# Reworked opening of the diffusion block: modulation rows turned by transposes and a reduction, identity loaded earlier, and a reordered pipeline across the tensor, scalar and vector engines

A Trainium2 kernel in raw Bass, reviewed for correctness before it was run.

## The reference

~~~python
import math
import jax
import jax.numpy as jnp
from jax import lax
import numpy as np
D_MODEL = 1024
BATCH = 1
SEQ = 256
DEPTH = 2
GRID_W = 64
CTX_LEN = 256
QBLK = 128
EPS = 1e-6
NEG_INF = -1e30
ROPE_DIM = 64
ROPE_BASE = 10000.0
N_MOD = 9
FFN_DIM = 2816
FFN_RES = 0.5
N_BRANCH = 3
DIFF_D = 64
DIFF_HEADS = D_MODEL // (2 * DIFF_D)
DIFF_V = 2 * DIFF_D
WIN_HEAD_DIM = 64
WIN_Q_HEADS = D_MODEL // WIN_HEAD_DIM
WIN_KV_HEADS = WIN_Q_HEADS // 4
WIN_GROUP = WIN_Q_HEADS // WIN_KV_HEADS
WINDOW = 128
WIN_SCALE = WIN_HEAD_DIM ** -0.5
MLA_HEADS = D_MODEL // 128
MLA_Q_RANK = 384
MLA_KV_RANK = 256
MLA_NOPE = 128
MLA_ROPE = ROPE_DIM
MLA_V = 128
MLA_SCALE = (MLA_NOPE + MLA_ROPE) ** -0.5
MIX_SPLITS = (
    DIFF_HEADS * 2 * DIFF_D,
    DIFF_HEADS * 2 * DIFF_D,
    DIFF_HEADS * DIFF_V,
    WIN_Q_HEADS * WIN_HEAD_DIM,
    WIN_KV_HEADS * WIN_HEAD_DIM,
    WIN_KV_HEADS * WIN_HEAD_DIM,
    MLA_Q_RANK,
    MLA_KV_RANK,
    MLA_ROPE,
    N_BRANCH * D_MODEL,
)
MIX_IN = sum(MIX_SPLITS)
MIX_CUTS = tuple(int(v) for v in np.cumsum(MIX_SPLITS)[:-1])
kernel_name = 'hybrid_diffusion_parallel_branch_block'
def rms_norm(x, g):
    xf = x.astype(jnp.float32)
    y = xf * lax.rsqrt(jnp.mean(xf * xf, axis=-1, keepdims=True) + EPS)
    return (y * g.astype(jnp.float32)).astype(x.dtype)
def modulate(x, shift, scale):
    return x * (1 + scale) + shift
def swiglu(x, w_in, w_out):
    a, b = jnp.split(x @ w_in, 2, axis=-1)
    return (jax.nn.silu(a) * b) @ w_out
def ffn_sublayer(t, shift, scale, gate, g_pre, g_post, w_in, w_out):
    y = swiglu(modulate(rms_norm(t, g_pre), shift, scale), w_in, w_out)
    return t + FFN_RES * gate * rms_norm(y, g_post)
def axial_rope_tables(n):
    rows = n // GRID_W
    row = jnp.repeat(jnp.arange(rows), GRID_W).astype(jnp.float32)
    col = jnp.tile(jnp.arange(GRID_W), rows).astype(jnp.float32)
    quarter = ROPE_DIM // 4
    inv_freq = 1.0 / (ROPE_BASE ** (jnp.arange(quarter, dtype=jnp.float32) / quarter))
    ang_r = row[:, None] * inv_freq
    ang_c = col[:, None] * inv_freq
    return (jnp.cos(ang_r), jnp.sin(ang_r), jnp.cos(ang_c), jnp.sin(ang_c))
def apply_rope2d(x, tabs):
    cr, sr, cc, sc = (t.reshape((1, t.shape[0]) + (1,) * (x.ndim - 3) + (t.shape[1],)) for t in tabs)
    xf = x.astype(jnp.float32)
    r1, r2, c1, c2 = jnp.split(xf, 4, axis=-1)
    out = jnp.concatenate([r1 * cr - r2 * sr, r2 * cr + r1 * sr,
                           c1 * cc - c2 * sc, c2 * cc + c1 * sc], axis=-1)
    return out.astype(x.dtype)
def maybe_rope(t, tabs):
    return t if tabs is None else apply_rope2d(t, tabs)
def project(hm, w_in):
    return jnp.split(hm @ w_in, MIX_CUTS, axis=-1)
def mixer_kv(parts, kv_norm_g, w_ukv, tabs):
    B, N = parts[0].shape[:2]
    a_k = maybe_rope(parts[1].reshape(B, N, DIFF_HEADS, 2, DIFF_D), tabs)
    a_v = parts[2].reshape(B, N, DIFF_HEADS, DIFF_V)
    b_k = maybe_rope(parts[4].reshape(B, N, WIN_KV_HEADS, WIN_HEAD_DIM), tabs)
    b_v = parts[5].reshape(B, N, WIN_KV_HEADS, WIN_HEAD_DIM)
    kv = (rms_norm(parts[7], kv_norm_g) @ w_ukv).reshape(B, N, MLA_HEADS, MLA_NOPE + MLA_V)
    c_kr = maybe_rope(parts[8], tabs)
    return (a_k, a_v, b_k, b_v, kv[..., :MLA_NOPE], c_kr, kv[..., MLA_NOPE:])
def mixer_q(parts, q_norm_g, w_uq, tabs):
    B, N = parts[0].shape[:2]
    a_q = maybe_rope(parts[0].reshape(B, N, DIFF_HEADS, 2, DIFF_D), tabs)
    b_q = maybe_rope(parts[3].reshape(B, N, WIN_KV_HEADS, WIN_GROUP, WIN_HEAD_DIM), tabs)
    q = (rms_norm(parts[6], q_norm_g) @ w_uq).reshape(B, N, MLA_HEADS, MLA_NOPE + MLA_ROPE)
    return (a_q, b_q, q[..., :MLA_NOPE], maybe_rope(q[..., MLA_NOPE:], tabs))
def diff_attend(q, k, v, lam):
    s = jnp.einsum('bqhnd,bkhnd->bhnqk', q, k, preferred_element_type=jnp.float32) / math.sqrt(DIFF_D)
    p = jax.nn.softmax(s, axis=-1)
    a = p[:, :, 0] - lam * p[:, :, 1]
    return jnp.einsum('bhqk,bkhe->bqhe', a.astype(v.dtype), v)
def sink_attend(q, segments, sink):
    B, Q = q.shape[:2]
    scores = []
    for k, v, mask in segments:
        s = jnp.einsum('bqhgd,bkhd->bhgqk', q, k, preferred_element_type=jnp.float32) * WIN_SCALE
        scores.append(s if mask is None else jnp.where(mask, s, NEG_INF))
    sink_col = jnp.broadcast_to(sink.astype(jnp.float32).reshape(1, WIN_KV_HEADS, WIN_GROUP, 1, 1),
                                (B, WIN_KV_HEADS, WIN_GROUP, Q, 1))
    p = jax.nn.softmax(jnp.concatenate(scores + [sink_col], axis=-1), axis=-1)
    outs = []
    start = 0
    for k, v, _ in segments:
        n = k.shape[1]
        outs.append(jnp.einsum('bhgqk,bkhd->bqhgd', p[..., start:start + n].astype(v.dtype), v))
        start += n
    return sum(outs[1:], outs[0])
def mla_attend(q_nope, q_rope, k_nope, k_rope, v):
    s = (jnp.einsum('bqhd,bkhd->bhqk', q_nope, k_nope, preferred_element_type=jnp.float32)
         + jnp.einsum('bqhr,bkr->bhqk', q_rope, k_rope, preferred_element_type=jnp.float32)) * MLA_SCALE
    p = jax.nn.softmax(s, axis=-1)
    return jnp.einsum('bhqk,bkhd->bqhd', p.astype(v.dtype), v)
def sweep_query_blocks(attend, qs, extra=()):
    S = qs[0].shape[1]
    nblk = S // QBLK
    blocks = tuple(jnp.moveaxis(q.reshape((q.shape[0], nblk, QBLK) + q.shape[2:]), 1, 0) for q in qs)
    out = lax.map(lambda xs: attend(*xs), blocks + tuple(extra))
    out = jnp.moveaxis(out, 0, 1)
    return out.reshape((out.shape[0], S) + out.shape[3:])
def band_blocks(t):
    B, S = t.shape[:2]
    nblk = S // QBLK
    tp = jnp.pad(t, [(0, 0), (QBLK, QBLK)] + [(0, 0)] * (t.ndim - 2))
    tp = tp.reshape((B, nblk + 2, QBLK) + t.shape[2:])
    band = jnp.concatenate([tp[:, :-2], tp[:, 1:-1], tp[:, 2:]], axis=2)
    return jnp.moveaxis(band, 1, 0)
def mix_latent(q, kv_lat, kv_ctx, lam, sink, band_mask, key_valid):
    a_q, b_q, c_qn, c_qr = q
    a_k, a_v, b_k, b_v, c_kn, c_kr, c_v = kv_lat
    ca_k, ca_v, cb_k, cb_v, cc_kn, cc_kr, cc_v = kv_ctx
    cat = lambda u, w: jnp.concatenate([u, w], axis=1)
    ka, va = cat(a_k, ca_k), cat(a_v, ca_v)
    ya = sweep_query_blocks(lambda qb: diff_attend(qb, ka, va, lam), (a_q,))
    yb = sweep_query_blocks(
        lambda qb, kb, vb, kvd: sink_attend(qb, ((kb, vb, band_mask & kvd[None, :]), (cb_k, cb_v, None)), sink),
        (b_q,), (band_blocks(b_k), band_blocks(b_v), key_valid))
    kn, kr, vc = cat(c_kn, cc_kn), cat(c_kr, cc_kr), cat(c_v, cc_v)
    yc = sweep_query_blocks(lambda qn, qr: mla_attend(qn, qr, kn, kr, vc), (c_qn, c_qr))
    return ya, yb, yc
def mix_context(q, kv_ctx, lam, sink):
    a_q, b_q, c_qn, c_qr = q
    a_k, a_v, b_k, b_v, c_kn, c_kr, c_v = kv_ctx
    ya = diff_attend(a_q, a_k, a_v, lam)
    yb = sink_attend(b_q, ((b_k, b_v, None),), sink)
    yc = mla_attend(c_qn, c_qr, c_kn, c_kr, c_v)
    return ya, yb, yc
def merge_branches(ya, yb, yc, gates, subln_g, lambda_init, branch_w, w_out):
    B, N = ya.shape[:2]
    ya = (rms_norm(ya, subln_g) * (1.0 - lambda_init)).reshape(B, N, DIFF_HEADS * DIFF_V)
    yb = yb.reshape(B, N, WIN_Q_HEADS * WIN_HEAD_DIM)
    yc = yc.reshape(B, N, MLA_HEADS * MLA_V)
    ga, gb, gc = jnp.split(jax.nn.sigmoid(gates), N_BRANCH, axis=-1)
    merged = ga * (ya @ branch_w[0]) + gb * (yb @ branch_w[1]) + gc * (yc @ branch_w[2])
    return merged @ w_out
def setup_inputs(seed: int = 0) -> dict:
    key = jax.random.key(seed)
    ks = jax.random.split(key, 19)
    nrm = lambda k, shape, scale: scale * jax.random.normal(k, shape, jnp.float32)
    return {
        'x': nrm(ks[0], (BATCH, SEQ, D_MODEL), 1.0),
        'c': nrm(ks[1], (BATCH, D_MODEL), 1.0),
        'ctx': nrm(ks[2], (BATCH, CTX_LEN, D_MODEL), 1.0),
        'c_ctx': nrm(ks[3], (D_MODEL,), 1.0),
        'ada_w': nrm(ks[4], (DEPTH, D_MODEL, N_MOD * D_MODEL), 0.3 * D_MODEL ** -0.5),
        'ada_b': nrm(ks[5], (DEPTH, N_MOD * D_MODEL), 0.02),
        'norm_g': 1.0 + nrm(ks[6], (DEPTH, 6, D_MODEL), 0.02),
        'ffn_w_in': nrm(ks[7], (DEPTH, 2, D_MODEL, 2 * FFN_DIM), D_MODEL ** -0.5),
        'ffn_w_out': nrm(ks[8], (DEPTH, 2, FFN_DIM, D_MODEL), FFN_DIM ** -0.5),
        'mix_w_in': nrm(ks[9], (DEPTH, D_MODEL, MIX_IN), D_MODEL ** -0.5),
        'diff_lambda': nrm(ks[10], (DEPTH, 4, DIFF_D), 0.1),
        'diff_subln_g': 1.0 + nrm(ks[11], (DEPTH, DIFF_V), 0.02),
        'win_sink': nrm(ks[12], (DEPTH, WIN_Q_HEADS), 0.5),
        'mla_q_norm_g': 1.0 + nrm(ks[13], (DEPTH, MLA_Q_RANK), 0.02),
        'mla_kv_norm_g': 1.0 + nrm(ks[14], (DEPTH, MLA_KV_RANK), 0.02),
        'mla_w_uq': nrm(ks[15], (DEPTH, MLA_Q_RANK, MLA_HEADS * (MLA_NOPE + MLA_ROPE)), MLA_Q_RANK ** -0.5),
        'mla_w_ukv': nrm(ks[16], (DEPTH, MLA_KV_RANK, MLA_HEADS * (MLA_NOPE + MLA_V)), MLA_KV_RANK ** -0.5),
        'branch_w': nrm(ks[17], (DEPTH, N_BRANCH, D_MODEL, D_MODEL), D_MODEL ** -0.5),
        'mix_w_out': nrm(ks[18], (DEPTH, D_MODEL, D_MODEL), D_MODEL ** -0.5),
    }
def reference(x, c, ctx, c_ctx, ada_w, ada_b, norm_g, ffn_w_in, ffn_w_out, mix_w_in,
              diff_lambda, diff_subln_g, win_sink, mla_q_norm_g, mla_kv_norm_g,
              mla_w_uq, mla_w_ukv, branch_w, mix_w_out):
    B, S, _ = x.shape
    tabs = axial_rope_tables(S)
    nblk = S // QBLK
    qq = jnp.arange(QBLK)[:, None]
    kk = jnp.arange(3 * QBLK)[None, :]
    band_mask = jnp.abs(kk - QBLK - qq) <= WINDOW
    kpos = jnp.arange(nblk)[:, None] * QBLK - QBLK + kk
    key_valid = (kpos >= 0) & (kpos < S)
    silu_c = jax.nn.silu(c)[:, None, :]
    silu_cc = jax.nn.silu(c_ctx)
    h = ctx
    for l in range(DEPTH):
        last = l == DEPTH - 1
        lambda_init = 0.8 - 0.6 * math.exp(-0.3 * l)
        mx = jnp.split(silu_c @ ada_w[l] + ada_b[l], N_MOD, axis=-1)
        mc = jnp.split(silu_cc @ ada_w[l] + ada_b[l], N_MOD, axis=-1)
        g = norm_g[l]
        dl = diff_lambda[l].astype(jnp.float32)
        lam = jnp.exp(jnp.sum(dl[0] * dl[1])) - jnp.exp(jnp.sum(dl[2] * dl[3])) + lambda_init
        x = ffn_sublayer(x, mx[0], mx[1], mx[2], g[0], g[1], ffn_w_in[l, 0], ffn_w_out[l, 0])
        h = ffn_sublayer(h, mc[0], mc[1], mc[2], g[0], g[1], ffn_w_in[l, 0], ffn_w_out[l, 0])
        px = project(modulate(rms_norm(x, g[2]), mx[3], mx[4]), mix_w_in[l])
        pc = project(modulate(rms_norm(h, g[2]), mc[3], mc[4]), mix_w_in[l])
        kv_x = mixer_kv(px, mla_kv_norm_g[l], mla_w_ukv[l], tabs)
        kv_c = mixer_kv(pc, mla_kv_norm_g[l], mla_w_ukv[l], None)
        q_x = mixer_q(px, mla_q_norm_g[l], mla_w_uq[l], tabs)
        ya, yb, yc = mix_latent(q_x, kv_x, kv_c, lam, win_sink[l], band_mask, key_valid)
        y = merge_branches(ya, yb, yc, px[9], diff_subln_g[l], lambda_init, branch_w[l], mix_w_out[l])
        x = x + mx[5] * rms_norm(y, g[3])
        if not last:
            q_c = mixer_q(pc, mla_q_norm_g[l], mla_w_uq[l], None)
            ca, cb, cc = mix_context(q_c, kv_c, lam, win_sink[l])
            yh = merge_branches(ca, cb, cc, pc[9], diff_subln_g[l], lambda_init, branch_w[l], mix_w_out[l])
            h = h + mc[5] * rms_norm(yh, g[3])
            h = ffn_sublayer(h, mc[6], mc[7], mc[8], g[4], g[5], ffn_w_in[l, 1], ffn_w_out[l, 1])
        x = ffn_sublayer(x, mx[6], mx[7], mx[8], g[4], g[5], ffn_w_in[l, 1], ffn_w_out[l, 1])
    return x
_drawn_inputs = setup_inputs
def setup_inputs(seed=0):
    import zlib
    import numpy as np
    out = dict(_drawn_inputs(seed))
    spreads = {}
    factors = {'norm_g': 5.389,
     'diff_lambda': 5.383,
     'diff_subln_g': 8.0,
     'win_sink': 8.0,
     'mla_q_norm_g': 8.0,
     'mla_kv_norm_g': 8.0}
    for name, (base, spread) in spreads.items():
        noise = np.random.default_rng([zlib.crc32(name.encode()), seed]).standard_normal(out[name].shape)
        drawn = base * np.exp(spread * noise) if base else spread * noise
        out[name] = jnp.asarray(drawn.astype(out[name].dtype))
    for name, factor in factors.items():
        out[name] = (out[name] * factor).astype(out[name].dtype)
    return out
~~~

## The kernel before

This version passed the check below.

Parts that the change does not touch are left out, as marked.

~~~python
import itertools
from contextlib import ExitStack
import numpy as np
import concourse.bass as bass
from concourse import mybir
F32 = mybir.dt.float32
F32R = mybir.dt.float32r
ALU = mybir.AluOpType
ACT = mybir.ActivationFunctionType
AX_X = mybir.AxisListType.X
PAGE = 2048
P = 128
D = 1024
KC = D // P
S = 256
T = 512
LAYERS = 2
FFN = 2816
FC = FFN // P
N_MOD = 9
GRID_W = 64
ROPE = 64
EPS = 1e-6
NEG = -1e30
WINDOW = 128
Q_RANK, KV_RANK = 384, 256
QC, KVC = Q_RANK // P, KV_RANK // P
HEAD_SCALE = 64 ** -0.5
MLA_SCALE = (128 + 64) ** -0.5
LN_EXP = "natural_log_exp_and_others"
SILU = "silu_and_others"
EXP_TANH = "exp_and_others"
RAW = 4
SPLIT = 2
BANKS = 2
SCORE, TURN, OUT = 2, 6, 7
TOKEN_BANKS = {("v_b", 0): [2, 3], ("v_a", 0): [4, 5, 2, 3], ("v_b", 1): [4, 5], ("v_a", 1): [2, 3, 4, 5],
               ("uv", 0): [2, 3, 4, 5, 6, 7, 4, 5]}
STAT = 6
ROWS_BANKS, MODS_BANKS = [2, 3], [4, 5]
HALF_STAT = 7
HEAD = 8
BATCHES = 2
GROUP = 1024
FIRST_ADA = 2
ADA_PAIR = 2
PAIRS = KC // ADA_PAIR
PAIR = ADA_PAIR * P
GROUPED = 32
OPENED = 2
ADA_RING = 2
# ... lines 52 to 270 left out
def build(nc, io, silu_rows, gate_rows, x_kept, out):
    plan, all_groups = make_plan()
    lambda_init = [0.8 - 0.6 * float(np.exp(-0.3 * l)) for l in range(LAYERS)]
    with ExitStack() as ctx:
        def sb(name, shape, dt=F32):
            return ctx.enter_context(nc.sbuf_tensor(name, shape, dt))
# ... lines 277 to 318 left out
        KB = 1024
# ... lines 320 to 368 left out
        ps = ctx.enter_context(nc.psum_tensor("ps", [P, 8, 512], F32))
        def sem(name):
            return ctx.enter_context(nc.semaphore(name))
        raw_loaded = [sem(f"raw_loaded{s}") for s in range(RAW)]
        shift_w_loaded = [sem(f"shift_w_loaded{s}") for s in range(PAIRS)]
        scale_w_loaded = [sem(f"scale_w_loaded{s}") for s in range(PAIRS)]
        ada_loaded = [sem(f"ada_loaded{s}") for s in range(ADA_RING)]
        x_loaded = [sem(f"x_loaded{b}") for b in range(BATCHES)]
        c_loaded = sem("c_loaded")
        biases_loaded = sem("biases_loaded")
        consts_loaded = sem("consts_loaded")
        consts_made = sem("consts_made")
        silu_c = sem("silu_c")
        silu_rows_made = sem("silu_rows_made")
        silu_rows_stored = sem("silu_rows_stored")
        c_row_loaded = sem("c_row_loaded")
        c_spread = sem("c_spread")
        hi_ready = sem("hi_ready")
        lo_ready = sem("lo_ready")
        group_used = sem("group_used")
        bank_free = [sem(f"bank_free{b}") for b in range(HEAD)]
        c_zeroed = sem("c_zeroed")
        sel_loaded = sem("sel_loaded")
        rows_made = sem("rows_made")
        rows_copied = sem("rows_copied")
        rows_turned_up = sem("rows_turned_up")
        mods_made = sem("mods_made")
        ada_dot = sem("ada_dot")
        done = {name: sem(f"{name}_done") for name in (
            "ghi", "glo", "gated", "xsq", "xsum", "sq", "acc", "stat", "inv", "x", "scaled", "xhi",
            "xlo", "rope", "m", "mhi", "mlo", "vk", "lsq", "lstat", "lln", "linv", "lvar", "lt", "lhi", "llo",
            "score", "bias", "exp", "prob", "turned", "pt", "pv", "yraw", "ysq", "yln", "yinv", "yfactor",
# ... lines 401 to 441 left out
        def sl(s):
            return slice(s * S, (s + 1) * S)
        def source(ph, i, j):
            w = io[ph.src or ph.kind][0 if ph.kind == "rows" else ph.layer]
            def pick(ap, index):
                if isinstance(index, int):
# ... lines 448 to 503 left out
        def side_start(ph):
            return ada_order.index((ph.layer, 7)) * KC
        assert ada_order == [divmod(n, N_MOD) for n in range(FIRST_ADA, LAYERS * N_MOD)]
        c_all = work[:, 0:4, :].rearrange("p c n -> p (c n)")
        products = work[:, 4:8, :].rearrange("p (s c) n -> p s (c n)", s=2)
        y_rows = work[:, 0:4, :].rearrange("p (b c) n -> p b (c n)", b=2)
        modulated = work[:, 4:8, :].rearrange("p c (h n) -> p (c h) n", n=S)
        row_sums, row_sum, row_inv = sd, nb, rc
        c_grouped = acc[:, 0:KC * GROUPED].rearrange("p (c n) -> p c n", n=GROUPED)
        sel = acc[:, KC * GROUPED:KC * GROUPED + 2]
        mod_rows = tmp[:, 1, :].rearrange("p (r n) -> p r n", n=PAIR)
        def opening_weights(n):
            pair, which = divmod(n, 2)
            w, loaded = (shift_w, shift_w_loaded) if which else (scale_w, scale_w_loaded)
            return w[:, pair, :, :], loaded[pair]
        def opened(ph, i, j):
            return ph.g == 0 and isinstance(i, int) and i == 0 and j < OPENED
        def x_rows(b, first=0, last=KC):
            return x[:, first:last, S + b * P:S + (b + 1) * P]
# ... lines 523 to 538 left out
        def newton_end(step, dve, dst, v):
            step(dve.scalar_tensor_tensor(dst, v, 1.5, dst, ALU.add, ALU.mult))
        def newton(step, dve, count, bank_, cols, width):
            dst, v = inv[:, cols], tmp[:, 0, cols]
            newton_start(dve, count, bank_, cols, width, v)
# ... lines 544 to 569 left out
        def act_attention(act, ph):
# ... lines 571 to 597 left out
            def output_high(b):
# ... lines 599 to 604 left out
                act.activation(dst, src, ACT.Copy).then_inc(done["yhi"], 1)
            def inverse(b):
                e = b % 2
                act.wait_ge(done["ysq"], base(ph, "ysq") + b + 1)
# ... lines 609 to 718 left out
        def pe_attention(pe, ph):
# ... lines 720 to 754 left out
            def turn(u, n):
# ... lines 756 to 760 left out
                for c in range(nk // P):
                    cs = slice(c * P, (c + 1) * P)
                    last = pe.transpose(ps[:, TURN, cs], prob(u)[:, n, cs], ident[:, :])
                last.then_inc(done["turned"], 1)
            def weighted(u):
# ... lines 766 to 772 left out
                for n, kc in pieces:
                        rows = slice(64 * n, 64 * n + 64) if ph.mode == "b" else slice(0, P)
                        first = {"a": b, "b": b // 4, "c": 2 * b + n}[ph.mode] * P + rows.start
                        vs = slice(first, first + rows.stop - rows.start)
                        qt = units[u][1]
                        to = n * S + qt % 2 * P if ph.mode == "c" else qt * P
# ... lines 779 to 782 left out
            def turn_output(b):
# ... lines 784 to 786 left out
                for t in range(ph.nq // P):
                    cs = slice(t * P, (t + 1) * P)
                    last = pe.transpose(ps[:, TURN, cs], yraw[:, b % 2, cs], ident[:, :])
                last.then_inc(done["yturned"], 1)
            scores(0)
# ... lines 792 to 820 left out
                for b in ended(ph, s - 6):
                    pool.wait_ge(done["yhi"], base(ph, "yhi") + b + 1)
                    pool.tensor_tensor(yalo[:, b, 0:nq], ya[:, b, 0:nq], yahi[:, b, 0:nq].bitcast(F32),
                                       ALU.subtract).then_inc(done["ylo"], 1)
                yield
        @block.sync
        def _(sp):
            sp.dma_start(cvec[:, :, :], io["cvec"]).then_inc(c_loaded, 16)
            sp.dma_start(c_row[0:1, :], io["c_rows"]).then_inc(c_row_loaded, 16)
            sp.dma_start(acc[:, KC * GROUPED:KC * GROUPED + 2], io["sel"]).then_inc(sel_loaded, 16)
            for b in range(BATCHES):
                some = slice(b * KC // BATCHES, (b + 1) * KC // BATCHES)
                sp.dma_start(x[:, some, :], io["x"][:, some, :]).then_inc(x_loaded[b], 16)
            for j in range(OPENED):
                sp.dma_start(raw[:, j, :], io["ffn_in"][0][0][j]).then_inc(raw_loaded[j], 16)
            sp.dma_start(ada_b[:, :, :, :, :], io["ada_b"]).then_inc(biases_loaded, 16)
            sp.dma_start(norm_g[:, :, :, :, :], io["norm_g"]).then_inc(biases_loaded, 16)
            for n in range(2 * PAIRS):
                w, loaded = opening_weights(n)
                sp.dma_start(w.rearrange("p c n -> p (c n)"), io["shift_w" if n % 2 else "scale_w"][n // 2])\
                    .then_inc(loaded, 16)
            sp.wait_ge(silu_rows_made, 2)
            sp.dma_start(silu_rows, c_row[0:1, :]).then_inc(silu_rows_stored, 16)
            def group_loads(ph, i):
                for j in range(ph.groups):
                    if opened(ph, i, j):
                        continue
                    g = Idx(ph.g + j, ph.groups, i)
                    wait(sp, lo_ready, g.val(1 - RAW))
                    src, n = source(ph, i, j)
                    sp.dma_start(raw[:, g.ring(RAW), 0:n], src).then_inc(raw_loaded[g.ring(RAW)], 16)
            for ph in plan:
                if ph.iters and ph.head:
                    for i in range(ph.iters):
                        group_loads(ph, i)
                elif ph.iters:
                    run(sp, ph, lambda i, ph=ph: group_loads(ph, i))
            for n in range(4):
                b, h = divmod(n, 2)
                some = slice(h * T, (h + 1) * T)
                sp.wait_ge(done["xout"], n + 1)
                sp.dma_start(out[b * P:(b + 1) * P, some], y_rows[:, b, some]).then_inc(stored, 16)
            sp.wait_ge(stored, 16 * 4)
        @block.gpsimd
        def _(pool):
            def add_square(n, number, cols):
                pool.wait_ge(done["sq"], n.val(1))
                wait(pool, done["acc"], n.val())
                pool.tensor_tensor(acc[:, cols], acc[:, cols], tmp[:, number, cols], ALU.add)\
                    .then_inc(done["acc"], 1)
            def squares_added(ph):
                for tile in range(ph.iters * ph.tiles):
# ... lines 873 to 876 left out
            def gate_as_rows(ph):
# ... lines 878 to 880 left out
                pool.dma_start(gate_rows[n:n + 1, :].rearrange("o (c p) -> p (o c)", p=P), column,
                               allow_slow_non_contiguous=True)\
                    .then_inc(gate_stored, 16)
                pool.wait_ge(gate_stored, 16 * (n + 1))
# ... lines 885 to 888 left out
            def load_ada(block):
                index = block.val()
                src = io["ada_rows"][index] if isinstance(index, int) else \
                    io["ada_rows"][bass.ds(index, 1)].rearrange("o p n -> (o p) n")
                slot = block.ring(ADA_RING)
                pool.dma_start(ada[:, slot, :], src).then_inc(ada_loaded[slot], 16)
# ... lines 895 to 911 left out
            def cosine(ph, i, j):
# ... lines 913 to 915 left out
                wait(pool, done["rope"], r.val(-1))
                pool.tensor_tensor(acc[:, r.ring(2) * S:(r.ring(2) + 1) * S],
                                   tmp[:, r.ring(2), 0:S], cos[:, :], ALU.mult).then_inc(rope_mul, 1)
            def pool_tiles(region):
                for ph in region.inside:
                    if ph.kind == "latnorm":
                        for tick in range(ticks_of(ph)):
                            yield
                    else:
                        for j in range(ph.tiles):
                            yield
                            if ph.kind == "rope":
                                cosine(ph, 0, j)
                            yield
            pool.wait_ge(shift_w_loaded[-1], 16)
            small = [(dlam, "dlam"), (subg, "subg"), (lat_g, "lat_g"), (cos, "cos"), (sin, "sin"), (ident, "ident"),
                     (mask, "mask")]
            for dst, name in small:
                pool.dma_start(dst[tuple([slice(None)] * len(dst.shape))], io[name]).then_inc(consts_loaded, 16)
            pool.dma_start(sink[:, :, :].rearrange("p l n -> p (l n)"),
                           io["sink"].to_broadcast([P, LAYERS * 16])).then_inc(consts_loaded, 16)
            for j in range(ADA_RING):
                load_ada(Idx(j, 0, 0))
            zeros = 0
            for ph in plan:
                if ph.kind == "ffn_in" and ph.vectors:
# ... lines 942 to 953 left out
                if ph.kind == "y" and not ph.overlapped:
                    if ph.fresh:
                        wait(pool, done["stat"], base(ph, "stat"))
                        wait(pool, done["rope"], base(ph, "rope"))
                        pool.memset(acc[:, :], 0.0).then_inc(acc_zero, 1)
                        zeros += 1
                        pool.wait_ge(acc_zero, zeros)
                    def body(i, ph=ph):
                        for j in range(ph.tiles):
                            add_square(Idx(base(ph, "sq") + j, ph.tiles, i), j % 2, ph.span)
                    run(pool, ph, body)
                if ph.kind == "attn" and ph.mode == "a":
                    interleave(ph, pool_attention(pool, ph), pool_tiles(ph))
                if ph.kind == "rope" and not ph.overlapped:
                    if base(ph, "rope") == 0:
                        pool.wait_ge(consts_loaded, 128)
                    def body(i, ph=ph):
                        for j in range(ph.tiles):
                            cosine(ph, i, j)
                            block = side_block(ph, i * ph.tiles + j) if ph.side else None
                            if block is not None and side_start(ph) <= block < side_start(ph) + KC - ADA_RING:
                                pool.wait_ge(ada_dot, 2 * (block + 1))
                                load_ada(Idx(block + ADA_RING, 0, 0))
                    if 0 in ph.side:
                        spread_c(ph, side_start(ph))
# ... lines 979 to 984 left out
        def _(act):
# ... lines 986 to 991 left out
            def split_hi(g):
# ... lines 993 to 996 left out
                act.activation(whi[:, g.ring(SPLIT), :], raw[:, g.ring(RAW), :], ACT.Copy).then_inc(hi_ready, 1)
            def inverse(bank, cols, width, stat, name="stat"):
                nonlocal steps
                dst = inv[:, cols]
# ... lines 1001 to 1015 left out
            def act_tile(ph, i, j):
# ... lines 1017 to 1028 left out
                if ph.kind == "rope":
# ... lines 1030 to 1032 left out
                    if tk == T:
                        last = act.activation(rope_dst(ph, i, j, slice(S, T)), out[:, S:T], ACT.Copy, scale=ph.scale)
                    last.then_inc(free, 1)
                elif ph.dst == "lat":
                    c = ph.first + j
                    if c == 0:
                        act.wait_ge(done["made"], base(ph, "made"))
                        act.activation(ident_r[:, :], ident[:, :], ACT.Copy)
                        act.activation(mask_r[:, :, :], mask[:, :, :], ACT.Copy).then_inc(mask_rounded, 1)
                    act.activation(lsq[:, c, 0:tk], out, ACT.Square).then_inc(done["lsq"], 1)
                    act.activation(lat[:, c, 0:tk], out, ACT.Copy).then_inc(free, 1)
# ... lines 1044 to 1089 left out
            def output_tile(ph, i, j):
                n, c = bank(ph, i, j), ph.first + i * ph.tiles + j
                act.wait_ge(group_used, last_group(ph, i, j).val(1))
                wait(act, done["acc"], Idx(base(ph, "sq") + j, ph.tiles, i).val(-1))
                act.activation(tmp[:, j % 2, ph.span], ps[:, n.ring(BANKS), ph.span], ACT.Square)\
                   .then_inc(done["sq"], 1)
# ... lines 1096 to 1131 left out
            def rows_high(ph, pair):
                name = "xmd" if pair % 2 else "xma"
                act.wait_ge(done[name], base(ph, name) + 2 * (pair // 2) + 2)
                some = slice(2 * pair, 2 * pair + 2)
                act.activation(xhi[:, some, 0:S], modulated[:, some, :], ACT.Copy).then_inc(done["xhi"], 2)
            def act_row_norm(ph):
# ... lines 1138 to 1164 left out
            def square(ph, b):
                act.wait_ge(done["x"], base(ph, "x") + b + 1)
                act.activation(squares[:, 4 * b:4 * b + 4, :], batch(x, ph, b), ACT.Square).then_inc(done["xsq"], 1)
            def normed_high(ph, c):
                l, sub = ph.pre
                act.wait_ge(done["scaled"], base(ph, "scaled") + c + 1)
                for s in streams(ph.span):
                    last = act.activation(xhi[:, c, sl(s)], work[:, c, sl(s)], ACT.Identity,
                                          bias=mods[:, l, 3 * sub, c, s:s + 1])
                last.then_inc(done["xhi"], 1)
            def act_norm(ph):
                inverse(HALF_STAT, ph.span, D, base(ph, "stat") + 1)
                yield
                yield
# ... lines 1179 to 1181 left out
                yield
                inverse(HALF_STAT, ph.span, D, base(ph, "stat") + 2)
                yield
                yield
                for c in range(0, KC, 2):
                    normed_high(ph, c)
                    normed_high(ph, c + 1)
                    yield
            def rows_copy(n):
                act.wait_ge(rows_made, n + 1)
                wait(act, rows_turned_up, n - 1)
                act.activation(mod_rows[:, n % 2, :], ps[:, ROWS_BANKS[n % 2], 0:PAIR], ACT.Copy)\
                   .then_inc(rows_copied, 1)
            def act_opening(ph):
                for b in range(BATCHES):
                    act.wait_ge(x_loaded[b], 16)
                    act.activation(batch(opening_squares, ph, b), batch(x, ph, b), ACT.Square)\
                       .then_inc(done["xsq"], 1)
                for j in range(OPENED):
                    split_hi(Idx(j, 0, 0))
                rows_copy(0)
                inverse(STAT, ph.span, D, 1)
                rows_copy(1)
                for pair in range(PAIRS):
                    for c in (2 * pair, 2 * pair + 1):
                        act.wait_ge(mods_made, 2 * pair + 2)
                        normed_high(ph, c)
                    if pair + 1 < PAIRS:
                        rows_copy(2 * pair + 2)
                        rows_copy(2 * pair + 3)
            use_table(SILU)
            act.wait_ge(c_loaded, 16)
            act.wait_ge(c_zeroed, 1)
            act.activation(c_grouped[:, :, 0:2], cvec[:, :, :], ACT.Silu).then_inc(silu_c, 1)
            act.wait_ge(c_row_loaded, 16)
            for s in range(2):
                row = c_row[0:1, s * D:(s + 1) * D]
                act.activation(row, row, ACT.Silu).then_inc(silu_rows_made, 1)
            use_table(LN_EXP)
            act.wait_ge(consts_made, 2)
            for ph in plan:
# ... lines 1223 to 1249 left out
                elif ph.kind == "y":
                    use_table(LN_EXP)
                    if ph is lambda_beside:
                        act.wait_ge(lam_sum, 1)
                        act.activation(elam[:, :, :], ps[:, STAT, 0:2 * LAYERS].rearrange("p (l n) -> p l n", n=2),
                                       ACT.Exp).then_inc(lam_exp, 1)
                    if ph.src == "ffn_out":
# ... lines 1257 to 1313 left out
        def _(dve):
# ... lines 1315 to 1372 left out
            def latents_scaled(ph):
                def refine(t, v, dst):
# ... lines 1375 to 1378 left out
                    step(dve.tensor_tensor(v, v, dst, ALU.mult))
                def scaled(c, tk, dst):
                    dve.scalar_tensor_tensor(lat[:, c, 0:tk], lat[:, c, 0:tk], lat_g[:, ph.layer, c:c + 1], dst,
                                             ALU.mult, ALU.mult).then_inc(done["lt"], 1)
                def low(c):
# ... lines 1384 to 1391 left out
                newton_end(step, dve, inv[:, 0:q], lsq[:, 0, 0:q])
                scaled(0, q, inv[:, 0:q])
                yield
                yield
                scaled(1, q, inv[:, 0:q])
                scaled(2, q, inv[:, 0:q])
                yield
                yield
                refine(1, lsq[:, QC, 0:kv], acc[:, 0:kv])
                yield
                yield
                newton_end(step, dve, acc[:, 0:kv], lsq[:, QC, 0:kv])
                scaled(QC, kv, acc[:, 0:kv])
                yield
                yield
                scaled(QC + 1, kv, acc[:, 0:kv])
                low(0)
                yield
# ... lines 1410 to 1424 left out
                        for j in range(ph.tiles):
                            for half in dve_tile(ph, 0, j):
                                if side:
                                    next(side, None)
                                yield
            def mods_biased(n):
                pair, which = divmod(n, 2)
                some, m = slice(pair * ADA_PAIR, (pair + 1) * ADA_PAIR), 1 - which
                dve.wait_ge(rows_turned_up, n + 1)
                src = ps[:, MODS_BANKS[n % 2], 0:2 * ADA_PAIR].rearrange("p (c n) -> p c n", n=2)
                dst, b = mods[:, 0, m, some, :], ada_b[:, 0, m, some, :]
                if which:
                    dve.tensor_tensor(dst, src, b, ALU.add).then_inc(mods_made, 1)
                    return
                step(dve.tensor_tensor(dst, src, b, ALU.add))
                dve.scalar_tensor_tensor(dst, dst, 1.0, norm_g[:, 0, 0, some, :], ALU.add, ALU.mult)\
                   .then_inc(mods_made, 1)
            def opening_sums(ph):
                parts = [(0, 2, 2, 1), (4, 6, 2, 2), (0, 4, 2, 0), (0, 1, 1, 0)]
                for n, (to, other, width, needs) in enumerate(parts):
                    if needs:
                        dve.wait_ge(done["xsq"], needs)
                    else:
                        dve.wait_ge(done["xsum"], n)
                    dst = opening_squares[:, to:to + width, :]
                    dve.tensor_tensor(dst, dst, opening_squares[:, other:other + width, :], ALU.add)\
                       .then_inc(done["xsum"], 1)
            def dve_opening(ph):
                opening_sums(ph)
                for j in range(OPENED):
                    split_lo(Idx(j, 0, 0))
                dve.wait_ge(biases_loaded, 32)
                mods_biased(0)
                newton(step, dve, 1, STAT, ph.span, D)
                mods_biased(1)
                dve.wait_ge(mods_made, 2)
                scaled(ph, 0)
                scaled(ph, 1)
                for pair in range(PAIRS):
                    for c in (2 * pair, 2 * pair + 1):
                        normed_low(ph, c)
                    if pair + 1 < PAIRS:
                        mods_biased(2 * pair + 2)
                        dve.wait_ge(mods_made, 2 * pair + 3)
                        scaled(ph, 2 * pair + 2)
                        scaled(ph, 2 * pair + 3)
                        mods_biased(2 * pair + 3)
                        dve.wait_ge(mods_made, 2 * pair + 4)
            def small_constants():
                dve.wait_ge(consts_loaded, 128)
                for l in range(LAYERS):
                    for n in range(2):
                        dve.tensor_tensor(dprod[:, l, n:n + 1], dlam[:, l, 2 * n:2 * n + 1],
                                          dlam[:, l, 2 * n + 1:2 * n + 2], ALU.mult).then_inc(consts_made, 1)
                for l in range(LAYERS):
                    step(dve.tensor_scalar(subg[:, l:l + 1], subg[:, l:l + 1], 1.0 - lambda_init[l], None, ALU.mult))
                step(dve.tensor_scalar(nsink[:, :, :], sink[:, :, :], -1.0, None, ALU.mult))
            def residual_ready(ph):
                l, sub = ph.post
                dve.wait_ge(done["made"], base(ph, "made"))
                if sub == 1:
                    dve.wait_ge(x_back, 16 * (l + 1))
            def scaled(ph, c):
                l, sub = ph.pre
                for s in streams(ph.span):
                    last = dve.scalar_tensor_tensor(work[:, c, sl(s)], x[:, c, sl(s)],
                                                    mods[:, l, 3 * sub + 1, c, s:s + 1], inv[:, sl(s)],
                                                    ALU.mult, ALU.mult)
                last.then_inc(done["scaled"], 1)
            def normed_low(ph, c):
                l, sub = ph.pre
                dve.wait_ge(done["xhi"], base(ph, "xhi") + c + 1)
# ... lines 1497 to 1517 left out
            def dve_norm(ph):
                newton(step, dve, base(ph, "inv") + 1, HALF_STAT, ph.span, D)
                residual_ready(ph)
                yield
# ... lines 1522 to 1530 left out
                yield
                newton(step, dve, base(ph, "inv") + 2, HALF_STAT, ph.span, D)
                yield
                for c in range(0, KC + 2, 2):
                    if c < KC:
                        scaled(ph, c)
                        scaled(ph, c + 1)
                    if c:
                        normed_low(ph, c - 2)
                        normed_low(ph, c - 1)
                    yield
            def row_gated(ph, h, b):
# ... lines 1543 to 1620 left out
            def finish_vectors(ph):
# ... lines 1622 to 1626 left out
                for l, m in ph.vectors:
                    if m % 3:
                        scale_or_gate(dve, l, m).then_inc(done["made"], 1)
            dve.memset(acc[:, 0:KC * GROUPED], 0.0).then_inc(c_zeroed, 1)
            dve.memset(ones[:, :], 1.0).then_inc(consts_made, 1)
            dve.memset(eps[:, :], EPS).then_inc(consts_made, 1)
# ... lines 1633 to 1738 left out
        def _(pe):
            def mod_rows_made(n):
                w, loaded = opening_weights(n)
                pe.wait_ge(loaded, 16)
                wait(pe, rows_copied, n - 1)
                many = P // GROUPED
                for half in range(KC // many):
                    for j in range(many):
                        c = many * half + j
                        last = pe.matmul(ps[j * GROUPED:(j + 1) * GROUPED, ROWS_BANKS[n % 2], 0:PAIR],
                                         c_grouped[:, c, :], w[:, c, :], start=half == 0,
                                         stop=half == KC // many - 1)
                last.then_inc(rows_made, 1)
            def mod_rows_turned(n):
                pe.wait_ge(rows_copied, n + 1)
                wait(pe, mods_made, n - 1)
                for t in range(ADA_PAIR):
                    last = pe.matmul(ps[:, MODS_BANKS[n % 2], 2 * t:2 * t + 2], mod_rows[:, n % 2, t * P:(t + 1) * P],
                                     sel, start=True, stop=True)
                last.then_inc(rows_turned_up, 1)
            def opening_products(pair, tile):
                pe.wait_ge(lo_ready, tile + 1)
                o = ps[:, tile, :]
                for c in (2 * pair, 2 * pair + 1):
                    pe.wait_ge(done["xlo"], c + 1)
                    cols = slice(c * P, (c + 1) * P)
                    pe.matmul(o, whi[:, tile, cols], xhi[:, c, :], start=c == 0, stop=False)
                    pe.matmul(o, whi[:, tile, cols], xlo[:, c, :], start=False, stop=False)
                    last = pe.matmul(o, wlo[:, tile, cols], xhi[:, c, :], start=False, stop=c == KC - 1)
                if pair == PAIRS - 1:
                    last.then_inc(group_used, 1)
            def pe_opening():
                pe.wait_ge(silu_c, 1)
                mod_rows_made(0)
                pe.wait_ge(done["xsum"], 4)
                pe.matmul(ps[:, STAT, :], ones[:, :], opening_squares[:, 0, :], start=True, stop=True)\
                  .then_inc(done["stat"], 1)
                pe.wait_ge(sel_loaded, 16)
                mod_rows_turned(0)
                mod_rows_made(1)
                mod_rows_turned(1)
                for pair in range(PAIRS):
                    for tile in range(OPENED):
                        if pair + 1 < PAIRS:
                            mod_rows_made(2 * pair + 2 + tile)
                            mod_rows_turned(2 * pair + 2 + tile)
                        opening_products(pair, tile)
            def group_pieces(ph, j):
                if ph.src == "ffn_out":
                    tile, part = divmod(j, 3)
                    n = KC if part < 2 else FC - 2 * KC
                    return [(tile, KC * part + c, c * P, part == 0 and c == 0, part == 2 and c == n - 1)
                            for c in range(n)]
                per, depth = ph.tiles // ph.groups, {"uq": QC, "uk": KVC}.get(ph.src, KC)
                return [(per * j + t, c, (t * depth + c) * P, c == 0, c == depth - 1)
                        for t in range(per) for c in range(depth)]
            def moving(ph, tile):
# ... lines 1796 to 1929 left out
            def pe_norm(ph):
                def total(parts):
# ... lines 1932 to 1934 left out
                    last.then_inc(done["stat"], 1)
                pe.wait_ge(done["acc"], base(ph, "acc"))
                pe.wait_ge(done["refined"], base(ph, "inv"))
                wait(pe, done["yraw"], base(ph, "yraw"))
# ... lines 1939 to 1949 left out
            for ph in plan:
# ... lines 1951 to 1979 left out
                elif ph.iters and not ph.overlapped:
                    if ph is lambda_beside:
                        pe.wait_ge(consts_made, 2 + 2 * LAYERS)
                        pe.wait_ge(done["refined"], 1)
                        pe.matmul(ps[:, STAT, 0:2 * LAYERS], ones[0:64, :],
                                  dprod[:, :, :].rearrange("p l n -> p (l n)"), start=True, stop=True)\
                          .then_inc(lam_sum, 1)
                    def body(i, ph=ph):
# ... lines 1988 to 2007 left out
def layout(x, c, ctx, c_ctx, ada_w, ada_b, norm_g, ffn_w_in, ffn_w_out, mix_w_in, diff_lambda, diff_subln_g,
           win_sink, mla_q_norm_g, mla_kv_norm_g, mla_w_uq, mla_w_ukv, branch_w, mix_w_out):
    L = LAYERS
    a = {}
    a["x"] = np.concatenate([x[0], ctx[0]], 0).T.reshape(KC, P, T).transpose(1, 0, 2)
    a["cvec"] = np.stack([c[0], c_ctx], -1).reshape(KC, P, 2).transpose(1, 0, 2)
    a["c_rows"] = np.concatenate([c[0], c_ctx])[None, :]
    pairs = ada_w[0][:, :2 * D].reshape(KC, P, 2, PAIRS, PAIR).transpose(2, 3, 1, 0, 4).reshape(2, PAIRS, P, KC * PAIR)
    a["shift_w"], a["scale_w"] = pairs[0], pairs[1]
    a["sel"] = (np.arange(P)[:, None] % GROUPED == np.arange(2)[None, :]).astype(np.float32)
    a["ada_rows"] = ada_w.transpose(0, 2, 1).reshape(-1, P, D)[FIRST_ADA * KC:]
    a["ada_b"] = np.repeat(ada_b.reshape(L, N_MOD, KC, P).transpose(3, 0, 1, 2)[..., None], 2, -1)
    a["norm_g"] = np.repeat(norm_g.reshape(L, 6, KC, P).transpose(3, 0, 1, 2)[..., None], 2, -1)
    ab = blocked(ffn_w_in).reshape(L, 2, 2, FC, P, D).transpose(0, 1, 3, 2, 4, 5)
    a["ffn_in"] = ab.reshape(L, 2, 2 * FC, P, D)
    a["ffn_out"] = blocked(ffn_w_out)
    cuts = np.cumsum([D, D, D, D, 256, 256, Q_RANK, KV_RANK, ROPE])
    aq, ak, av, bq, bk, bv, cq, ckv, ckr, gates = np.split(mix_w_in, cuts, axis=-1)
    a["qk_a"] = np.concatenate([blocked(aq), blocked(ak)], 1)
# ... lines 2027 to 2045 left out
    a["out_rows"] = by_rows(ffn_w_out[L - 1:, 1], 512, 2)
    a["subg"] = diff_subln_g.T
    lat_g = np.concatenate([mla_q_norm_g, mla_kv_norm_g], -1)
    a["lat_g"] = lat_g.reshape(L, QC + KVC, P).transpose(2, 0, 1)
    a["dlam"] = diff_lambda.transpose(2, 0, 1)
    a["sink"] = win_sink.reshape(L, 2, 2, 4).transpose(0, 1, 3, 2).reshape(1, L * 16)
    token = np.arange(S)
    quarter = ROPE // 4
    freq = (1.0 / (np.float32(10000.0) ** (np.arange(quarter, dtype=np.float32) / np.float32(quarter))))
    freq = freq.astype(np.float32)
    row, col = (token // GRID_W).astype(np.float32), (token % GRID_W).astype(np.float32)
    angles = np.concatenate([freq[:, None] * row] * 2 + [freq[:, None] * col] * 2, 0).astype(np.float32)
    sign = np.where(np.arange(ROPE) // quarter % 2 == 0, -1.0, 1.0)[:, None].astype(np.float32)
    a["cos"] = np.concatenate([np.cos(angles)] * 2, 0).astype(np.float32)
    a["sin"] = np.concatenate([np.sin(angles) * sign] * 2, 0).astype(np.float32)
    a["ident"] = np.eye(P, dtype=np.float32)
    i = np.arange(P)
    later, earlier = i[None, :] > i[:, None], i[None, :] < i[:, None]
    a["mask"] = np.where(np.stack([later, earlier], 1), np.float32(NEG), np.float32(0.0)).astype(np.float32)
    return {name: np.ascontiguousarray(t) for name, t in a.items()}
def kernel(**inputs):
# ... lines 2067 to 2070 left out
    io = {name: nc.dram_tensor(f"in_{name}", t.shape, F32, kind="ExternalInput").ap()
          for name, t in arrays.items()}
    out = nc.dram_tensor("out", (S, D), F32, kind="ExternalOutput").ap()
    silu_rows = nc.dram_tensor("silu_rows", (1, 2 * D), F32).ap()
    gate_rows = nc.dram_tensor("gate_rows", (2, D), F32).ap()
    x_kept = nc.dram_tensor("x_kept", (P, KC, T), F32).ap()
    build(nc, io, silu_rows, gate_rows, x_kept, out)
    r = run_bass_kernel_spmd(nc, [{f"in_{name}": t for name, t in arrays.items()}], core_ids=[0])
    y = r.results[0]["out"]
    return y.reshape(1, S, D)
~~~

## The change

The opening computes the first shift and scale vectors as rows in PSUM and turns them into columns. The change replaces the product with the `sel` matrix by 128×128 transposes against `ident`, and the vector engine then sums the four partial rows with `tensor_reduce`. The RMS statistic now goes first, and row production runs three rows ahead of the products, so that row copies, transposes, normalisation and the first FFN products overlap better. `ident` moves to an early load on the sync queue with its own semaphore, and the count of the remaining constants falls to match.

~~~diff
--- before.py
+++ after.py
@@ -387,9 +387,9 @@
         lo_ready = sem("lo_ready")
         group_used = sem("group_used")
         bank_free = [sem(f"bank_free{b}") for b in range(HEAD)]
         c_zeroed = sem("c_zeroed")
-        sel_loaded = sem("sel_loaded")
+        ident_loaded = sem("ident_loaded")
         rows_made = sem("rows_made")
         rows_copied = sem("rows_copied")
         rows_turned_up = sem("rows_turned_up")
         mods_made = sem("mods_made")
@@ -509,9 +509,8 @@
         y_rows = work[:, 0:4, :].rearrange("p (b c) n -> p b (c n)", b=2)
         modulated = work[:, 4:8, :].rearrange("p c (h n) -> p (c h) n", n=S)
         row_sums, row_sum, row_inv = sd, nb, rc
         c_grouped = acc[:, 0:KC * GROUPED].rearrange("p (c n) -> p c n", n=GROUPED)
-        sel = acc[:, KC * GROUPED:KC * GROUPED + 2]
         mod_rows = tmp[:, 1, :].rearrange("p (r n) -> p r n", n=PAIR)
         def opening_weights(n):
             pair, which = divmod(n, 2)
             w, loaded = (shift_w, shift_w_loaded) if which else (scale_w, scale_w_loaded)
@@ -826,9 +825,9 @@
         @block.sync
         def _(sp):
             sp.dma_start(cvec[:, :, :], io["cvec"]).then_inc(c_loaded, 16)
             sp.dma_start(c_row[0:1, :], io["c_rows"]).then_inc(c_row_loaded, 16)
-            sp.dma_start(acc[:, KC * GROUPED:KC * GROUPED + 2], io["sel"]).then_inc(sel_loaded, 16)
+            sp.dma_start(ident[:, :], io["ident"]).then_inc(ident_loaded, 16)
             for b in range(BATCHES):
                 some = slice(b * KC // BATCHES, (b + 1) * KC // BATCHES)
                 sp.dma_start(x[:, some, :], io["x"][:, some, :]).then_inc(x_loaded[b], 16)
             for j in range(OPENED):
@@ -927,10 +926,9 @@
                             if ph.kind == "rope":
                                 cosine(ph, 0, j)
                             yield
             pool.wait_ge(shift_w_loaded[-1], 16)
-            small = [(dlam, "dlam"), (subg, "subg"), (lat_g, "lat_g"), (cos, "cos"), (sin, "sin"), (ident, "ident"),
-                     (mask, "mask")]
+            small = [(dlam, "dlam"), (subg, "subg"), (lat_g, "lat_g"), (cos, "cos"), (sin, "sin"), (mask, "mask")]
             for dst, name in small:
                 pool.dma_start(dst[tuple([slice(None)] * len(dst.shape))], io[name]).then_inc(consts_loaded, 16)
             pool.dma_start(sink[:, :, :].rearrange("p l n -> p (l n)"),
                            io["sink"].to_broadcast([P, LAYERS * 16])).then_inc(consts_loaded, 16)
@@ -965,9 +963,9 @@
                 if ph.kind == "attn" and ph.mode == "a":
                     interleave(ph, pool_attention(pool, ph), pool_tiles(ph))
                 if ph.kind == "rope" and not ph.overlapped:
                     if base(ph, "rope") == 0:
-                        pool.wait_ge(consts_loaded, 128)
+                        pool.wait_ge(consts_loaded, 112)
                     def body(i, ph=ph):
                         for j in range(ph.tiles):
                             cosine(ph, i, j)
                             block = side_block(ph, i * ph.tiles + j) if ph.side else None
@@ -1198,18 +1196,18 @@
                     act.activation(batch(opening_squares, ph, b), batch(x, ph, b), ACT.Square)\
                        .then_inc(done["xsq"], 1)
                 for j in range(OPENED):
                     split_hi(Idx(j, 0, 0))
+                inverse(STAT, ph.span, D, 1)
                 rows_copy(0)
-                inverse(STAT, ph.span, D, 1)
                 rows_copy(1)
-                for pair in range(PAIRS):
-                    for c in (2 * pair, 2 * pair + 1):
-                        act.wait_ge(mods_made, 2 * pair + 2)
-                        normed_high(ph, c)
-                    if pair + 1 < PAIRS:
-                        rows_copy(2 * pair + 2)
-                        rows_copy(2 * pair + 3)
+                rows_copy(2)
+                for c in range(KC):
+                    n = c + ADA_PAIR + 1
+                    act.wait_ge(mods_made, c // 2 * 2 + 2)
+                    normed_high(ph, c)
+                    if n < 2 * PAIRS:
+                        rows_copy(n)
             use_table(SILU)
             act.wait_ge(c_loaded, 16)
             act.wait_ge(c_zeroed, 1)
             act.activation(c_grouped[:, :, 0:2], cvec[:, :, :], ACT.Silu).then_inc(silu_c, 1)
@@ -1430,14 +1428,15 @@
             def mods_biased(n):
                 pair, which = divmod(n, 2)
                 some, m = slice(pair * ADA_PAIR, (pair + 1) * ADA_PAIR), 1 - which
                 dve.wait_ge(rows_turned_up, n + 1)
-                src = ps[:, MODS_BANKS[n % 2], 0:2 * ADA_PAIR].rearrange("p (c n) -> p c n", n=2)
+                turned_rows = ps[:, MODS_BANKS[n % 2], 0:PAIR].rearrange("p (t j m) -> p t m j", t=ADA_PAIR, m=GROUPED)
                 dst, b = mods[:, 0, m, some, :], ada_b[:, 0, m, some, :]
+                step(dve.tensor_reduce(dst, turned_rows[:, :, 0:2, :], AX_X, ALU.add))
                 if which:
-                    dve.tensor_tensor(dst, src, b, ALU.add).then_inc(mods_made, 1)
+                    dve.tensor_tensor(dst, dst, b, ALU.add).then_inc(mods_made, 1)
                     return
-                step(dve.tensor_tensor(dst, src, b, ALU.add))
+                step(dve.tensor_tensor(dst, dst, b, ALU.add))
                 dve.scalar_tensor_tensor(dst, dst, 1.0, norm_g[:, 0, 0, some, :], ALU.add, ALU.mult)\
                    .then_inc(mods_made, 1)
             def opening_sums(ph):
                 parts = [(0, 2, 2, 1), (4, 6, 2, 2), (0, 4, 2, 0), (0, 1, 1, 0)]
@@ -1452,27 +1451,29 @@
             def dve_opening(ph):
                 opening_sums(ph)
                 for j in range(OPENED):
                     split_lo(Idx(j, 0, 0))
+                newton(step, dve, 1, STAT, ph.span, D)
                 dve.wait_ge(biases_loaded, 32)
                 mods_biased(0)
-                newton(step, dve, 1, STAT, ph.span, D)
                 mods_biased(1)
                 dve.wait_ge(mods_made, 2)
                 scaled(ph, 0)
                 scaled(ph, 1)
                 for pair in range(PAIRS):
-                    for c in (2 * pair, 2 * pair + 1):
-                        normed_low(ph, c)
-                    if pair + 1 < PAIRS:
-                        mods_biased(2 * pair + 2)
-                        dve.wait_ge(mods_made, 2 * pair + 3)
-                        scaled(ph, 2 * pair + 2)
-                        scaled(ph, 2 * pair + 3)
-                        mods_biased(2 * pair + 3)
-                        dve.wait_ge(mods_made, 2 * pair + 4)
+                    n = 2 * pair + 2
+                    normed_low(ph, 2 * pair)
+                    if n < 2 * PAIRS:
+                        mods_biased(n)
+                    normed_low(ph, 2 * pair + 1)
+                    if n < 2 * PAIRS:
+                        dve.wait_ge(mods_made, n + 1)
+                        scaled(ph, n)
+                        scaled(ph, n + 1)
+                        mods_biased(n + 1)
+                        dve.wait_ge(mods_made, n + 2)
             def small_constants():
-                dve.wait_ge(consts_loaded, 128)
+                dve.wait_ge(consts_loaded, 112)
                 for l in range(LAYERS):
                     for n in range(2):
                         dve.tensor_tensor(dprod[:, l, n:n + 1], dlam[:, l, 2 * n:2 * n + 1],
                                           dlam[:, l, 2 * n + 1:2 * n + 2], ALU.mult).then_inc(consts_made, 1)
@@ -1752,10 +1753,10 @@
             def mod_rows_turned(n):
                 pe.wait_ge(rows_copied, n + 1)
                 wait(pe, mods_made, n - 1)
                 for t in range(ADA_PAIR):
-                    last = pe.matmul(ps[:, MODS_BANKS[n % 2], 2 * t:2 * t + 2], mod_rows[:, n % 2, t * P:(t + 1) * P],
-                                     sel, start=True, stop=True)
+                    cols = slice(t * P, (t + 1) * P)
+                    last = pe.transpose(ps[:, MODS_BANKS[n % 2], cols], mod_rows[:, n % 2, cols], ident[:, :])
                 last.then_inc(rows_turned_up, 1)
             def opening_products(pair, tile):
                 pe.wait_ge(lo_ready, tile + 1)
                 o = ps[:, tile, :]
@@ -1767,23 +1768,24 @@
                     last = pe.matmul(o, wlo[:, tile, cols], xhi[:, c, :], start=False, stop=c == KC - 1)
                 if pair == PAIRS - 1:
                     last.then_inc(group_used, 1)
             def pe_opening():
-                pe.wait_ge(silu_c, 1)
-                mod_rows_made(0)
                 pe.wait_ge(done["xsum"], 4)
                 pe.matmul(ps[:, STAT, :], ones[:, :], opening_squares[:, 0, :], start=True, stop=True)\
                   .then_inc(done["stat"], 1)
-                pe.wait_ge(sel_loaded, 16)
-                mod_rows_turned(0)
-                mod_rows_made(1)
-                mod_rows_turned(1)
+                pe.wait_ge(silu_c, 1)
+                pe.wait_ge(ident_loaded, 16)
+                for n in range(ADA_PAIR + 1):
+                    mod_rows_made(n)
+                    mod_rows_turned(n)
                 for pair in range(PAIRS):
                     for tile in range(OPENED):
-                        if pair + 1 < PAIRS:
-                            mod_rows_made(2 * pair + 2 + tile)
-                            mod_rows_turned(2 * pair + 2 + tile)
+                        n = 2 * pair + tile + ADA_PAIR + 1
+                        if n < 2 * PAIRS:
+                            mod_rows_made(n)
                         opening_products(pair, tile)
+                        if n < 2 * PAIRS:
+                            mod_rows_turned(n)
             def group_pieces(ph, j):
                 if ph.src == "ffn_out":
                     tile, part = divmod(j, 3)
                     n = KC if part < 2 else FC - 2 * KC
@@ -2013,9 +2015,8 @@
     a["cvec"] = np.stack([c[0], c_ctx], -1).reshape(KC, P, 2).transpose(1, 0, 2)
     a["c_rows"] = np.concatenate([c[0], c_ctx])[None, :]
     pairs = ada_w[0][:, :2 * D].reshape(KC, P, 2, PAIRS, PAIR).transpose(2, 3, 1, 0, 4).reshape(2, PAIRS, P, KC * PAIR)
     a["shift_w"], a["scale_w"] = pairs[0], pairs[1]
-    a["sel"] = (np.arange(P)[:, None] % GROUPED == np.arange(2)[None, :]).astype(np.float32)
     a["ada_rows"] = ada_w.transpose(0, 2, 1).reshape(-1, P, D)[FIRST_ADA * KC:]
     a["ada_b"] = np.repeat(ada_b.reshape(L, N_MOD, KC, P).transpose(3, 0, 1, 2)[..., None], 2, -1)
     a["norm_g"] = np.repeat(norm_g.reshape(L, 6, KC, P).transpose(3, 0, 1, 2)[..., None], 2, -1)
     ab = blocked(ffn_w_in).reshape(L, 2, 2, FC, P, D).transpose(0, 1, 3, 2, 4, 5)
~~~

## The check

The check is the build for the chip, then a run in the instruction-level simulator with its race detector on. The run must end, and the outputs must be finite and agree with the reference within bounds. The ways it can end:

A. it passes
B. a data race: two accesses to the same memory (SBUF, PSUM or DRAM) that nothing orders, a PSUM bank conflict among them
C. a semaphore race: a wait that different increments can meet, or an increment or clear that is not ordered with a wait and can change what the wait sees
D. deadlock or hang: instructions wait on each other for ever, whether the build finds the cycle, the simulator stops, or the run times out
E. NaN or inf turns up in an output or on the way
F. wrong values: finite, but they differ from the reference by more than the check allows
G. a read of memory that was never written or still holds another tile's data, or an access out of bounds
H. the build refuses the kernel: no space, an operand or instruction that the hardware rules do not allow, or a check of the builder such as low-precision accumulation
I. the chip stops the program with an error

## The review, before the run

**Wait cycle across tensor, scalar and vector engines (highest risk).** There are eight rows, n = 0..7.
- The tensor engine issues stat, then made/turned 0, 1, 2. It then does made(3), products(0,0), turned(3), made(4), products(0,1), turned(4), and so on.
- `inverse` needs only stat 1, which is now first. `newton` follows it, so `mods_biased(0)` is free when turned(2) waits for `mods_made` ≥ 1.
- ACT at c=0 copies row 3. That needs `rows_made` 4, and made(3) stands before products(0,0).
- At c=1, `normed_high(1)` comes before `rows_copy(4)`. So xhi reaches 2, `normed_low(1)` gives xlo 2, products(0,0) finish, and turned(3) and made(4) follow.
- At c=2, `rows_copy(5)` needs made(5), which precedes products(1,0). `normed_low(3)` then gets xhi 4 from c=3.
- `mods_biased(3)` needs turned 4, reached after products(0,0). `mods_biased(5)` needs turned 6, after products(1,0). `mods_biased(7)` needs turned 8, after products(2,0).
- The chain ends at pair 3, where n ≥ 8 skips. No cycle.

**Row banks 2 and 3.** made(n) waits `rows_copied` ≥ n−1, so row n−2 has been copied out. `rows_copy(n)` waits `rows_made` ≥ n+1. Safe.

**`mod_rows` slots.** `wait(act, rows_turned_up, n - 1)` covers the read by turned(n−2). `newton` uses `tmp[:, 0]`, and `mod_rows` is `tmp[:, 1]`. Disjoint.

**Mods banks 4 and 5.** turned(n) waits `mods_made` ≥ n−1. That increment follows the stepped reduction, which alone reads PSUM. Later use of these banks is ordered by xlo 8, which follows `mods_biased(7)`.

**Transpose and reduction.** Row q = 32j+m of block t lands in column 128t+32j+m. The view `"p (t j m) -> p t m j"` with t=2, m=32 gives j=4. The slice is [P,2,2,4], reduced over X to [P,2,2], the shape of `mods[:, 0, m, some, :]`. It gives the same sum as `sel`, in fp32. Two transposes share a bank in disjoint columns and nothing accumulates across them, which the Trainium skill's PSUM page allows.

**Uninitialised reads.** The rows matmuls write four 32-partition strips, so all 128 rows are defined. Columns 2..31 of `c_grouped` are zero by `c_zeroed`, seen through `silu_c`.

**`ident`.** The tensor engine waits `ident_loaded` 16 before any row. ACT reads `ident` later for `ident_r`, after waiting on `rows_made`, which follows that wait. The earlier load cannot newly overlap an opening buffer: the old load waited only for `shift_w_loaded[-1]`, which frees nothing.

**`consts_loaded`.** Six entries in `small` plus `sink` make 7 × 16 = 112. Both shown waits use 112.

**`ones` before stat.** xsum 4 depends on xsq, which ACT signals only after `consts_made` ≥ 2. The order survives although `silu_c` is now waited later.

**`acc` reuse.** Stat no longer follows made(0). It never covered made(1..7), so whatever already ordered the pool memset after row 7 also covers row 0.

**Same-engine hazards on the vector engine.** The reduce is stepped, and so is the bias add of the scale rows. `scaled` and the shift reads follow explicit `mods_made` waits (n+1, n+2). ACT's thresholds of 2,2,4,4,6,6,8,8 match the shift rows.

**Least trusted place.** The `tensor_reduce` call over a permuted PSUM view in `mods_biased` deserves the least trust, because its positional arguments cannot be compared with another shown call. Next is any unseen use of `sel` or of the old constant count. `AX_X` is already imported, and both shown `consts_loaded` waits and the shown `sel` uses are updated together.

Chances: A 88%, B 4%, C 1%, D 2%, E 0.5%, F 1.5%, G 1%, H 2%, I 0%.

Forecast: A.

## The result

The version passed the check. It also gave the right result on a Trainium2 chip.

## Which parts matter

Each of these was run through the same check:

- the change without its part at lines 969 to 1211 (from `pool.wait_ge(consts_loaded, 128)`) of the kernel before: deadlocked ("DeadlockException: Deadlock detected! / simulate(): machine quiescent with 25 timeline(s) still parked — deadlock: /   core 0 I-13140: parked on DeviceAcquire { device: Engine { engine: PE, component: WAIT_STAGE }, role: OTHER, parts: DeviceParts { mask: 65535, mode: 0 } }")

## Why

**The count of `consts_loaded`.** This is one of the two parts the left-out run bears on. `ident` left the list `small`, so six DMAs remain there and `sink` makes seven. Each adds 16, giving 112. The early load adds to `ident_loaded` instead, so no line shown lifts `consts_loaded` past 112. The two shown waiters, the pool at the first rope phase and `small_constants` on the vector engine, both ask for 112.

Leaving out lines 969 to 1211 restores two things: `pool.wait_ge(consts_loaded, 128)` and the old order in `act_opening`. That run deadlocked. In code order the pool issues its seven loads, then meets the wait for 128. No later increment is shown, so it stays there and never issues `cosine`. This alone is enough for a deadlock.

The tool message names only a parked `PE` wait stage, with no semaphore. It therefore does not say which of the two restored pieces stopped the run. A trace of the old scalar order against the new tensor order finds no cycle. `rows_copy(2)` sits behind `normed_high(0)` and `normed_high(1)`, and those need only rows 0 and 1. `rows_copy(4)` sits behind `normed_high(3)`, which needs rows 2 and 3, both turned before the tensor engine reaches turned(4). The same holds at rows 6 and 7. So the stale 128 is the likely cause; the old scalar order alone was not run.

**The three-row lead.** The tensor engine runs made and turned for rows 0 to 2. It then runs made(3), products(0,0), turned(3), made(4), products(0,1), turned(4), and so on. ACT copies rows 0, 1 and 2, then alternates `normed_high(c)` with `rows_copy(c + 3)`. Row 3 is made before products(0,0). Row 4 is made after it, and products(0,0) needs `xlo` 2, hence `normed_high(1)`, which stands before `rows_copy(4)`.

One row deeper on ACT would fail. `rows_copy(4)` ahead of `normed_high(1)` would wait for made(4), which stands behind products(0,0), which would wait for `normed_high(1)`. This was not run.

**Buffers used again.** The lead still fits two slots:
- For `ROWS_BANKS`, made(n) has `wait(pe, rows_copied, n - 1)`.
- For `mod_rows`, `rows_copy` has `wait(act, rows_turned_up, n - 1)`.
- For `MODS_BANKS`, turned(n) has `wait(pe, mods_made, n - 1)`. The only PSUM read in `mods_biased` is the stepped `tensor_reduce`, which precedes the increment.

**Layout of the sum.** Partition 32j + m of block t (strip j, stream m) lands after the transpose in column 128t + 32j + m. The view `"p (t j m) -> p t m j"` puts j innermost, and the slice `0:2` on m keeps the two streams. `AX_X` therefore sums the four strips into a [P, 2, 2] result that fits `mods[:, 0, m, some, :]`. Leaving the view in order t, j, m would have summed over the wrong axis (not run). The two transposes fill disjoint columns of a bank and nothing accumulates there, a case the Trainium skill's PSUM page allows.

**`ident`.** `pe.wait_ge(ident_loaded, 16)` precedes every transpose of the opening. ACT's later read for `ident_r` follows its waits on `rows_made`, which the tensor engine raises only after that wait.

The evidence does not isolate the other parts of the change.

## On a chip

A chip run bears on whether each same-engine dependence on the vector engine, such as the reduction followed by the bias add on `dst`, really waits, since the Trainium skill's page "VectorE: DVE Perf Modes" reports stale reads on silicon without a semaphore. Here the reduction goes through `step`, whose body is not shown, and the run on the chip gave the right result. Nothing shown says how many chip runs there were.

## The review in hindsight

The forecast of A was right. Two steps decided it. One was the trace of rows 0 to 7 across the three engines, including the point that `normed_high(1)` "comes before `rows_copy(4)`". The other was the count "7 × 16 = 112" matched against both shown waits.

The left-out run is consistent with the second step: by the code shown, a wait for 128 on a semaphore that reaches 112 would leave the pool stuck, though that run also restored the old scalar order.

The review placed its least trust in the permuted `tensor_reduce`, which turned out sound; its own index arithmetic had already shown the layout to be right. It treated the `consts_loaded` count briefly, named an unseen use of the old count as its next doubt, and did not say that a missed waiter there would be a deadlock. That is a matter of emphasis rather than an error.

## What to carry to other kernels

When a load moves from a shared counting semaphore to its own, recount the total, find every waiter on the old one, and see that every reader of the moved data is ordered after the new one. In this kernel a run that restored a wait for 128, with only 112 delivered by the lines shown, and the old scalar order with it, deadlocked. When a pipeline's lead grows, write the new order of each engine side by side and walk every trip, checking that each producer stands before the instruction its consumer is blocking.
